# A change to a kernel

A Trainium2 kernel in raw Bass. Each change is traced through the code before it is run; then its result is given, and at the end why.

## The inputs

From the reference program:

~~~python
D_MODEL = 1024
BATCH = 1
SEQ = 256
DEPTH = 2
N_MEM = 256
D_FF = 2816
EPS = 1e-6
GLA_HEADS = 4
GLA_DK = D_MODEL // 2 // GLA_HEADS
GLA_DV = D_MODEL // GLA_HEADS
GLA_GATE_RANK = 16
GLA_GATE_TAU = 16.0
GLA_CHUNK = 64
MLA_HEADS = 8
MLA_Q_RANK = 384
MLA_KV_RANK = 256
MLA_NOPE = 128
MLA_ROPE = 64
MLA_DV = 128
ROPE_BASE = 10000.0
Q_BLOCK = 128
MEM_HEADS = 4
MEM_DH = 128
MEM_Q_WIDTH = MEM_HEADS * MEM_DH
MIX_WIDTH = D_MODEL + MEM_Q_WIDTH
GLA_WIDTHS = (GLA_HEADS * GLA_DK, GLA_HEADS * GLA_DK, GLA_HEADS * GLA_DV,
              GLA_GATE_RANK, GLA_HEADS * GLA_DV, MEM_Q_WIDTH)
GLA_IN = sum(GLA_WIDTHS)
GLA_SPLITS = tuple(int(c) for c in np.cumsum(GLA_WIDTHS)[:-1])
MLA_WIDTHS = (MLA_Q_RANK, MLA_KV_RANK, MLA_ROPE, MEM_Q_WIDTH)
MLA_IN = sum(MLA_WIDTHS)
MLA_SPLITS = tuple(int(c) for c in np.cumsum(MLA_WIDTHS)[:-1])
N_GLA = (DEPTH + 1) // 2
N_MLA = DEPTH // 2
DEPTH_2 = 1
D_MIX = D_MODEL
D_LRU = D_MIX // 2
LRU_HEADS = 8
CONV_WIDTH = 4
LRU_C = 8.0
def setup_inputs(seed=0):
    out = dict(first_inputs(seed))
    for name, value in second_inputs(seed + 1).items():
        if name != "x":
            out[name + "_2"] = value
    return out
def setup_inputs(seed=0):
    import zlib
    import numpy as np
    out = dict(_drawn_inputs(seed))
    spreads = {}
    factors = {'ffn1_norm': 3.083,
     'ffn2_norm': 3.936,
     'mem_norm': 7.709,
     'memq_norm': 8.0,
     'memk_norm': 8.0,
     'gla_out_norm': 4.093,
     'mla_q_norm': 8.0,
     'mla_kv_norm': 8.0,
     'mla_qn_norm': 8.0,
     'mla_qr_norm': 8.0,
     'mla_kn_norm': 8.0,
     'mla_kr_norm': 8.0,
     'norm1_g_2': 4.01,
     'conv_b_2': 3.542,
     'lru_ba_f_2': 29.041,
     'lru_bx_f_2': 27.014,
     'lru_ba_b_2': 33.028,
     'lru_bx_b_2': 21.443,
     'norm2_g_2': 4.974,
     'normf_g_2': 22.856}
    for name, (base, spread) in spreads.items():
        noise = np.random.default_rng([zlib.crc32(name.encode()), seed]).standard_normal(out[name].shape)
        drawn = base * np.exp(spread * noise) if base else spread * noise
        out[name] = __import__('jax').numpy.asarray(drawn.astype(out[name].dtype))
    for name, factor in factors.items():
        out[name] = (out[name] * factor).astype(out[name].dtype)
    return out
~~~

## The kernel

This version passes the check below. Parts that the changes do not touch are left out, as marked.

~~~python
from contextlib import ExitStack
import concourse.bass as bass
from concourse import mybir
import numpy as np
ALU = mybir.AluOpType
ACT = mybir.ActivationFunctionType
AX = mybir.AxisListType
F32 = mybir.dt.float32
F32R = mybir.dt.float32r
BF16 = mybir.dt.bfloat16
I32 = mybir.dt.int32
P = 128
D = 1024
KD = D // P
T = 256
TT = T // P
FF = 2816
EPS = 1e-6
# ... lines 19 to 23 left out
GH, GDK, GDV, GRANK, GC = 4, 128, 256, 16, 64
TAU = 16.0
MH, NOPE, ROPE, MDV = 8, 128, 64, 128
QR, KVR = 384, 256
EH, EDH = 4, 128
MEMW = EH * EDH
CAT = (D + MEMW) // P
DL = 512
CT = DL // P
CONV = 4
LRU_C = 8.0
# ... lines 35 to 41 stand in the diff
MIX_SLOTS = 4
NEG = -1.0e30
VROW = {}
def _pack(names):
    at = 0
    for name, n in names:
        VROW[name] = at
        at += n
    return at
NVA = _pack([("ffn1", 16), ("ffn2", 16), ("mix", 16), ("mem", 16), ("norm1", 8), ("norm2", 8), ("gla_b", 4),
# ... lines 52 to 59 stand in the diff
    i = np.arange(P)
    c[:, C_ID:C_ID + P] = np.eye(P)
    c[:, C_ONES:C_ONES + P] = 1.0
    c[:, C_BLK:C_BLK + P] = (i[:, None] // ROPE) == (i[None, :] // ROPE)
    rot = np.zeros((P, P), np.float32)
    h = ROPE // 2
    for m in range(P):
        if m % ROPE < h:
            rot[m + h, m] = -1.0
        else:
            rot[m - h, m] = 1.0
    c[:, C_ROT:C_ROT + P] = rot
    c[:, C_CAUSAL:C_CAUSAL + P] = np.where(i[None, :] <= i[:, None], 0.0, NEG)
    c[:, C_GMASK:C_GMASK + P] = (i[:, None] // GC == i[None, :] // GC) & (i[:, None] <= i[None, :])
    c[:, C_IOTA:C_IOTA + CAP] = 1.0 + np.arange(CAP)
# ... lines 75 to 80 stand in the diff
    ang = np.arange(T, dtype=np.float32)[:, None] * inv[None, :].astype(np.float32)
    cos, sin = np.cos(ang).T, np.sin(ang).T
    return np.concatenate([np.tile(cos, (4, 1)), np.tile(sin, (4, 1))], axis=1).astype(np.float32)
def fourier_constants():
    n = np.arange(P)
    wd = 2 * np.pi * ((n[:, None] * n[None, :]) % P) / P
    s = np.arange(T)
    ws = 2 * np.pi * ((s[:, None] * s[None, :]) % T) / T
    scale = 1.0 / np.sqrt(T * P)
    cs = np.cos(ws).reshape(TT, P, T).transpose(1, 0, 2).reshape(P, TT * T)
    ss = -np.sin(ws).reshape(TT, P, T).transpose(1, 0, 2).reshape(P, TT * T)
    return np.concatenate([np.cos(wd) * scale, np.sin(wd) * scale, cs, ss], axis=1).astype(np.float32)
def program(nc, A, out):
    ctx = ExitStack()
    with ctx:
        def sem(name):
            return ctx.enter_context(nc.semaphore(name))
# ... lines 98 to 112 left out
        xT = words(KD * T).rearrange("p (k t) -> p k t", k=KD)
        xn = words(TT * D).rearrange("p (t d) -> p t d", t=TT)
# ... lines 115 to 120 left out
        cst = words(NCONST)
        ident, ones = cst[:, C_ID:C_ID + P], cst[:, C_ONES:C_ONES + P]
        blk, rotm = cst[:, C_BLK:C_BLK + P], cst[:, C_ROT:C_ROT + P]
        causal, gmask = cst[:, C_CAUSAL:C_CAUSAL + P], cst[:, C_GMASK:C_GMASK + P].bitcast(I32)
        mean = cst[:, C_MEAN:C_MEAN + P]
        iota, pidx, epsc = cst[:, C_IOTA:C_IOTA + CAP], cst[:, C_PIDX:C_PIDX + 1], cst[:, C_EPS:C_EPS + 1]
        vec = words(NVA + NVB)
        lam8 = words(8)
        small = words(256)
        rrow = words(T)
        x = xnT.rearrange("p k t -> p (k t)").rearrange("p (t d) -> p t d", t=TT)
        sq = xn.rearrange("p t d -> p (t d)")
        xs = sq.rearrange("p (k t) -> p k t", k=KD)
        up_sb = sq[:, 2 * T:4 * T].rearrange("p (j t) -> p j t", j=2)
        rcol = small[:, 28:30]
# ... lines 136 to 148 left out
        def vcol(name, i=0):
            base = VROW[name] + (NVA if name in ("ba_f", "bx_f", "lam_f", "ba_b", "bx_b", "lam_b") else 0)
            return vec[:, base + i:base + i + 1]
        ps = ctx.enter_context(nc.psum_tensor("ps", [P, 8, HALF], F32))
# ... lines 153 to 180 left out
        router_loaded = sem("router_loaded")
# ... lines 182 to 205 left out
        tile_done = sem("tile_done")
        act_out = sem("act_out")
        dve_out = sem("dve_out")
        act_chain = sem("act_chain")
        dve_chain = sem("dve_chain")
# ... lines 211 to 213 left out
        y_bank = sem("y_bank")
        nsq_done = sem("nsq_done")
        sum_done = sem("sum_done")
        rsum_done = sem("rsum_done")
        r_root = sem("r_root")
        r_done = sem("r_done")
# ... lines 220 to 225 stand in the diff
        memT_done = sem("memT_done")
        stored = sem("stored")
        vec_loaded = sem("vec_loaded")
        zero_ready = sem("zero_ready")
        mem_ssq = sem("mem_ssq")
        mem_n = sem("mem_n")
# ... lines 232 to 268 left out
        r_aff = sem("r_aff")
# ... lines 270 to 293 left out
        def plan(name, bnk, eng):
            count[eng] += 1
            where[name] = (len(order), bnk, eng, count[eng])
            order.append(name)
        def done(name):
            return where[name][0] + 1
        def out_of(name):
            _, _, eng, n = where[name]
            return (act_out if eng == "act" else dve_out), n
        def tbank(name):
            return bank(where[name][1])
# ... lines 305 to 364 left out
        for nms, eng in ([(f"qn{2 * pr}", f"qn{2 * pr + 1}", f"qr{pr}"), "both"] for pr in range(MH // 2)):
# ... lines 366 to 412 left out
        for i in range(1, CT):
            plan(f"fo{i}", g % 8, "dve")
            g += 1
        for i in range(CT):
            for t in range(TT):
                plan(f"fa{i}{t}", g % 8, "dve")
# ... lines 419 to 429 stand in the diff
        plan("cum", 3, "dve")
        prev, seen = {}, {}
        for name in order:
            b = where[name][1]
            prev[name] = seen.get(b)
            seen[b] = name
# ... lines 436 to 451 left out
        def mix_slot_free(eng, n):
# ... lines 453 to 474 left out
            eng.wait_ge(tile_done, done(task))
# ... lines 476 to 513 left out
        def mix_hi_part(key):
            kind, i = hi_home[split_no[key]]
            return sq if kind == "squares" else slot(i) if kind == "ring" else view(i, SLOT)
        def view(off, n):
            assert off + n <= ARENA
            return arena[:, off:off + n]
        def flat(ap):
            return ap.rearrange("p a b -> p (a b)")
        def v3(off, a, b):
            return view(off, a * b).rearrange("p (a b) -> p a b", a=a)
        xT_lo = v3(6160, KD, T)
        hid_lo = view(8208, 4 * CW).rearrange("p (b j t) -> p b j t", b=2, j=2)
        PAR = (0, 0, 1, 1)
        def w_hi(f, b, i):
            return view((9232, 0)[1 - b if f == 3 else b] + i * SLOT, SLOT)
# ... lines 529 to 541 left out
        al_T = view(17408, T)
        alow_w = view(17664, KD * GRANK).rearrange("p (k c) -> p k c", k=KD)
        alow_hi = view(18048, KD * GRANK).rearrange("p (k c) -> p k c", k=KD)
        alpha_w = view(8208, GH * GDK)
# ... lines 546 to 551 left out
        gout = view(17792, GDV)
        resetm = memT.rearrange("p k t -> p (k t)")[:, 0:GH * T]
        cq, ckv, krt = v3(9216, 3, T), v3(9984, 2, T), view(10496, T)
        qn_T, qr_T = v3(10752, MH, T), v3(12800, MH // 2, T)
        kn_T = v3(13824, MH, T)
        rope_t = view(17424, 2 * T)
# ... lines 558 to 561 left out
        ul = view(8208, CT * 260).rearrange("p (c t) -> p c t", c=CT)
# ... lines 563 to 565 left out
        fab = view(12320, 8 * T).rearrange("p (i t c) -> p i t c", i=CT, t=TT)
        fc = view(14368, NFOUR)
        lw = view(16252, 16 * P).rearrange("p (m c n) -> p m c n", m=4, c=CT)
        esilu, ehid, ehT = [flat(memhat)[:, i * HALF:(i + 1) * HALF] for i in range(3)]
        xe = flat(memhat)[:, 3 * HALF:3 * HALF + KD * CAP].rearrange("p (k s) -> p k s", k=KD)
        eout = flat(xT)[:, 0:2 * HALF].rearrange("p (h n) -> p h n", h=2)
        E0 = 8 * SLOT
        aff = v3(E0, TT, NE)
        slot_rows = v3(E0 + 32, TT, NE + 1)
        S1 = v3(E0 + 72, TT, CAP)
# ... lines 576 to 586 stand in the diff
            if isinstance(c, int) and c < 2 and f != 2:
                if f:
                    eng.wait_ge(used, NCH * f)
            else:
                eng.wait_ge(used, NCH * f + c - 1)
        def filled(f, c, b):
# ... lines 593 to 601 left out
        def _(sp):
            def w8(w, c0, n):
                return w.rearrange("(k p) n -> p k n", p=P)[:, :, c0:c0 + n]
            def gu_loads(f, c, b):
                L, second = f // 2, f % 2
                wg, wu = [A[f"ffn{second + 1}_w_{n}"][L] for n in ("gate", "up")]
# ... lines 608 to 614 left out
            def dn_load(f, c, b):
                wd = A[f"ffn{f % 2 + 1}_w_down"][f // 2]
# ... lines 617 to 624 left out
            def ffn_loads(f):
                p = PAR[f]
                if f == 0:
# ... lines 628 to 630 left out
                    sp.dma_start(mem_rows, A["mem"][0].rearrange("(t p) d -> p t d", p=P)).then_inc(mem_loaded, 16)
# ... lines 632 to 639 left out
            def mix_loads(n0, n1):
                for n in range(n0, n1):
# ... lines 642 to 648 left out
                    if what.startswith("memkv"):
                        dst, src = s.rearrange("p (k n) -> p k n", k=KD), w8(A["mem_w_kv"][int(what[-1])], i * CW, CW)
                    elif what == "gla":
                        dst, src = s.rearrange("p (k n) -> p k n", k=KD), w8(A["gla_w_in"][0], i, CW)
                    elif what == "mla":
                        dst, src = s.rearrange("p (k n) -> p k n", k=KD)[:, :, 0:i[1]], w8(A["mla_w_in"][0], i[0], i[1])
                        if i[1] < CW:
                            sp.dma_start(s.rearrange("p (k n) -> p k n", k=KD)[:, :, i[1]:CW],
                                         w8(A["mla_w_in"][0], i[0] + P, ROPE)).then_inc(mix_ready[n % MIX_SLOTS], 16)
                    elif what == "uq":
                        w = s[:, 0:3 * 384].rearrange("p (k n) -> p k n", k=3)
                        parts = [(w[:, :, h * NOPE:(h + 1) * NOPE], h * (NOPE + ROPE), NOPE) for h in range(2)]
                        parts += [(w[:, :, 2 * NOPE + h * ROPE:2 * NOPE + (h + 1) * ROPE], h * (NOPE + ROPE) + NOPE, ROPE)
                                  for h in range(2)]
                        for dst, c, width in parts[:-1]:
# ... lines 664 to 687 left out
            sp.dma_start(ident, A["const"][:, C_ID:C_ID + P]).then_inc(ident_loaded, 16)
            for t in range(TT):
                sp.dma_start(xn[:, t, :], A["x"][0][t * P:(t + 1) * P, :]).then_inc(x_loaded[t], 16)
# ... lines 691 to 694 left out
            sp.dma_start(rope_t, A["rope"]).then_inc(rope_loaded, 16)
# ... lines 696 to 699 left out
            for i, key in enumerate(LATE):
                sp.dma_start(mslot(key).rearrange("p (k n) -> p k n", k=KD), w8(A["w_in_2"], key[1] * CW, CW)).then_inc(late_loaded[i], 16)
            mix_loads(NMLA + 5, len(mix_slots))
            sp.wait_ge(dn_used, NFFN * NCH)
            for i in range(12):
                if i == 0:
                    sp.wait_ge(tile_done, done("fo3"))
                if i == 2:
                    sp.wait_ge(lru_in, 1)
                if i == 3:
                    sp.wait_ge(tile_done, done("fb3"))
# ... lines 711 to 795 left out
        def _(pe):
            def begin(name):
                if prev[name] is not None:
                    pe.wait_ge(*out_of(prev[name]))
            def end(ins):
                ins.then_inc(tile_done, 1)
            def fed(n, b):
                pe.wait_ge(xnT_dve, 4 * n + b + 1)
            def mean_square(n, to):
                pe.wait_ge(sum_done, n + 1)
                return pe.matmul(to[:, 0:T], mean, sq[:, 0:T], start=True, stop=True)
            def zero_y():
                for b in range(4, 8):
                    pe.matmul(bank(b), zero_bf[0:1, 0:P], zero_bf[0:1, :], start=True, stop=False,
                              skip_group_check=True)
            def ffn(f):
# ... lines 812 to 817 left out
                def gate_up_first(b):
                    if f:
                        pe.wait_ge(gu_split, NCH * f * 2 + 2)
                    for k in range(KD if f else 0):
                        if k % 2 == 0:
                            fed(n, k // 2)
                        for j in range(2):
                            for i in range(2):
                                y = ps[:, 2 * b + j, i * T:(i + 1) * T]
                                for m, (w_, x_) in enumerate(terms(b, i, j, k)):
                                    ins = pe.matmul(y, w_, x_, start=(k == i == m == 0), stop=(k == KD - 1 and m == 2),
                                                    skip_group_check=True)
# ... lines 830 to 885 left out
            def mem_turn():
                pe.wait_ge(r_done, 1)
# ... lines 888 to 936 left out
            def piece(name):
                _, sq, _, vals, m, _ = pieces[piece_no[name]]
# ... lines 939 to 959 left out
            def head_values(kind, values, h):
# ... lines 961 to 963 left out
                for mt in range(TT):
                    q0 = P if causal_ and mt else 0
                    ins = pe.matmul(tbank(f"{tag}.pv{h}")[:, q0:T], values[:, mt, h * P:(h + 1) * P],
                                    pT[:, h % 2, mt * T + q0:(mt + 1) * T], start=(mt == 0), stop=(mt == 1),
                                    skip_group_check=True)
# ... lines 969 to 1212 left out
            for k in range(KD):
                if k % 2 == 0:
                    fed(6, k // 2)
                for i in range(CT):
# ... lines 1217 to 1221 left out
                    if k == KD - 1:
                        end(ins)
            end(mean_square(6, tbank("R6")))
            def gate_or_four(w, i):
                wt = weights(("win2", (2 if w == "lg" else 4) + i // 2))
                begin(f"{w}{i}")
                end(turned_split(f"{w}{i}", wt, (i % 2) * P, XNT))
# ... lines 1229 to 1232 left out
            for dr in range(2):
                for j, w in enumerate("ri"):
                    for i in range(CT):
                        begin(f"l{w}{dr}{i}")
                        pe.wait_ge(conv_done, i + 1)
                        end(pe.matmul(tbank(f"l{w}{dr}{i}")[:, 0:T], lw[:, 2 * dr + j, i, :], conv[:, i, :],
# ... lines 1239 to 1242 left out
            for i in range(CT):
                pe.wait_ge(*out_of(f"fo{i}"))
                for t in range(TT):
                    begin(f"fa{i}{t}")
                    end(pe.matmul(tbank(f"fa{i}{t}")[:, 0:2 * P], four[:, i, t * P:(t + 1) * P], fc[:, 0:2 * P],
                                  start=True, stop=True))
            for i in range(CT):
                begin(f"fb{i}")
# ... lines 1251 to 1253 left out
                        at = 2 * P + (2 * cs + t) * T
                        ins = pe.matmul(tbank(f"fb{i}")[:, 0:T], fab[:, i, t, cs * P:(cs + 1) * P], fc[:, at:at + T],
                                        start=(cs == 0 and t == 0), stop=(cs == 1 and t == 1))
                end(ins)
            project_out()
            pe.wait_ge(rwg_done, 1)
# ... lines 1260 to 1268 stand in the diff
                for k in range(4):
                    ins = pe.matmul(tbank(f"xr{2 * t + h}")[:, k * P:(k + 1) * P], xT[:, 4 * h + k, t * P:(t + 1) * P],
                                    ident, start=(k == 0), stop=False, skip_group_check=True)
                end(ins)
            def keep_warm(n):
# ... lines 1274 to 1295 stand in the diff
            pe.wait_ge(r_work, 1)
            for t in range(TT):
                ins = pe.transpose(tbank("slt")[:, t * NE:(t + 1) * NE], work[0:NE, t * P:(t + 1) * P],
                                   ident[0:NE, 0:NE])
            end(ins)
            keep_warm(WARM[1])
            begin("cum")
            pe.wait_ge(tri_ready, 1)
            pe.wait_ge(*out_of("slt"))
            for i, (t, m, of) in enumerate(((0, tri, 0), (1, ones, 0), (1, tri, 1))):
                ins = pe.matmul(tbank("cum")[:, t * NE:(t + 1) * NE], m, mask[:, of, :], start=(i == 0), stop=(i != 1),
                                skip_group_check=True)
            end(ins)
            keep_warm(WARM[2])
            for i in range(4):
                pe.wait_ge(*out_of(f"xr{i}"))
            def gather(e, first=False):
                pe.wait_ge(onehot_ready, e + 1)
                for k in range(KD):
                    for t in range(TT):
                        b = bank(2) if first and k >= KD // 2 else bank(1)
                        ins = pe.matmul(b[:, T + k * CAP:T + (k + 1) * CAP], xn[:, t, k * P:(k + 1) * P], S1[:, t, :],
                                        start=(t == 0 and k in (0, KD // 2 if first else 0)), stop=(t == TT - 1),
                                        skip_group_check=True)
# ... lines 1320 to 1322 left out
            def combine(e, h, tiles=range(TT)):
                pe.wait_ge((eo_act, eo_dve)[h], e + 1)
                for t in tiles:
                    ins = pe.matmul(ybank[:, t, h, :], pe_T[:, t, :], eout[:, h, :], start=False, stop=False,
                                    skip_group_check=True)
                    ins.then_inc(y_done if h == 0 or t == 0 else cmb_done, 1)
            def expert(e, n0, q, first=False, third=False):
# ... lines 1330 to 1337 left out
                for i in range(8):
                    half = i // 4
# ... lines 1340 to 1348 left out
                    for kk in range(2):
                        k = 2 * (i % 4) + kk
                        for j in range(NJ):
                            ins = pe.matmul(ps[j * CAP:(j + 1) * CAP, half, :], xe[:, k, :],
# ... lines 1353 to 1400 left out
        def _(act):
            chain = [0]
            def link(ins):
                chain[0] += 1
                ins.then_inc(act_chain, 1)
                act.wait_ge(act_chain, chain[0])
# ... lines 1407 to 1415 left out
            def squares(b):
                act.activation(sq[:, b * 2 * T:(b + 1) * 2 * T], flat(xT[:, 2 * b:2 * b + 2, :]),
                               ACT.Square).then_inc(nsq_done, 1)
            def root(of):
                act.activation(rrow, of, ACT.Sqrt, bias=epsc).then_inc(r_root, 1)
# ... lines 1421 to 1452 left out
            def ffn(f):
# ... lines 1454 to 1457 left out
                if f == 0:
                    act.wait_ge(mem_loaded, 16)
                    for t in range(TT):
                        act.activation(memT[:, 4 * t:4 * t + 4, :], mem_rows[:, t, :], ACT.Square,
                                       accum_out=small[:, 18 + t:19 + t]).then_inc(mem_ssq, 1)
# ... lines 1463 to 1465 left out
                if f == 0:
                    act.wait_ge(mem_ssq, 2)
                    act.activation(small[:, 18:20], small[:, 18:20], ACT.Sqrt, bias=epsc, scale=1.0 / D).then_inc(mem_ssq, 1)
# ... lines 1469 to 1491 left out
            def evac(name, dst, src=None, func=ACT.Copy, **kw):
                if where[name][2] != "act":
                    return
                act.wait_ge(tile_done, done(name))
                src = tbank(name)[:, 0:T] if src is None else src
                act.activation(dst, src, func, **kw).then_inc(act_out, 1)
            def mem_kv(L, n):
                for h in range(EH):
# ... lines 1500 to 1502 left out
                    if h == 2:
                        act.wait_ge(tile_done, done(f"R{n}"))
# ... lines 1505 to 1510 left out
            def piece_squares(name):
                i = piece_no[name]
                _, sq, _, vals, _, _ = pieces[i]
                if i >= 2:
                    act.wait_ge(tile_done, done(pieces[i - 2][0]))
# ... lines 1516 to 1526 left out
            def piece_root(name):
# ... lines 1528 to 1530 left out
                act.activation(rs[:, 0:n], rs[:, 0:n], ACT.Exp, scale=-0.5).then_inc(rs_done, 1)
# ... lines 1532 to 1541 left out
            def head_exp(kind, i):
                tag, n, causal_, _, at, before = kind
                act.wait_ge(mx_done, before + i + 1)
                for t in range(TT):
                    m = (t + 1) * P if causal_ else T
                    ins = act.activation(pp[:, i % 4, t, 0:m], tbank(f"{tag}.sc{i}")[:, t * T:t * T + m], ACT.Exp,
                                         bias=stat(at, i, 0)[:, t:t + 1], accum_out=stat(at, i, 4)[:, t:t + 1])
                ins.then_inc(act_out, 1)
            def head_copy(kind, h):
                tag, n, causal_, _, at, before = kind
                act.wait_ge(tile_done, done(f"{tag}.tr{h}"))
# ... lines 1553 to 1569 left out
            act.dma_start(vec, A["vecs"][:, 0:NVA + NVB]).then_inc(vec_loaded, 16)
# ... lines 1571 to 1581 left out
            act.dma_start(cst[:, P:NCONST], A["const"][:, P:NCONST]).then_inc(const_loaded, 16)
            act.dma_start(alow_w, A["vecs"][:, NVA + NVB:NVEC].rearrange("p (k c) -> p k c", k=KD)).then_inc(alow_loaded, 16)
# ... lines 1584 to 1589 left out
            act.dma_start(alpha_w[0:GRANK, :], A["gla_w_alpha"][0]).then_inc(alpha_loaded, 16)
            act.dma_start(gout, A["gla_out_norm"][0].partition_broadcast(P)).then_inc(gout_loaded, 16)
# ... lines 1592 to 1606 left out
            act.activation(small[:, 20:28], lam8, ACT.Exp, scale=-1.0).then_inc(lam_exp, 1)
            act.activation(bcum, bcum, ACT.Ln, bias=1.0).then_inc(g_ln, 1)
            split_ahead(("gla", 1024 + CW))
            act.wait_ge(g_diff, 2)
            act.activation(qi, bcum, ACT.Exp, scale=1.0 / TAU).then_inc(g_exp, 1)
            act.activation(qe, gt1, ACT.Exp, scale=1.0 / TAU).then_inc(g_exp, 1)
            act.activation(ke, gt1, ACT.Exp, scale=-1.0 / TAU).then_inc(g_exp, 1)
            act.wait_ge(g_diff, 3)
            act.activation(kdec, kdec, ACT.Exp, scale=1.0 / TAU).then_inc(g_exp, 1)
# ... lines 1616 to 1637 left out
            def gla_squares():
                for t in range(TT):
                    for h in range(GH):
# ... lines 1641 to 1643 left out
                        act.activation(gt1[:, h, :], o_rows[:, t, h * GDV:(h + 1) * GDV], ACT.Square,
                                       accum_out=small[:, 32 + 4 * t + h:33 + 4 * t + h]).then_inc(go_ssq, 1)
            def gla_root():
                act.wait_ge(go_ssq, TT * GH)
                act.activation(small[:, 32:40], small[:, 32:40], ACT.Sqrt, bias=epsc, scale=1.0 / GDV).then_inc(go_ssq, 1)
# ... lines 1649 to 1733 left out
            cat_part(1, 5, "m.pv7")
            for s in WOUT[1][:-2]:
                split_ahead(("wout1", s))
            act.wait_ge(wout_used, CAT // 2 + 1)
            split_gu(3, 0, 1)
            feed(5)
# ... lines 1740 to 1746 stand in the diff
                split_mix(("win2", i))
            act.activation(small[:, 46:47], epsc, ACT.Sqrt)
            evac("R6", rrow, func=ACT.Sqrt, bias=epsc)
            for s in WOUT2[:3]:
                split_mix(("wout2", s))
            for dr in range(2):
                r_, i_, a_, b_ = lru_bufs(dr)
                for w, buf, bias in (("r", r_, "ba"), ("i", i_, "bx")):
                    for i in range(CT):
                        evac(f"l{w}{dr}{i}", buf[:, i, :], func=ACT.Sigmoid, bias=vcol(f"{bias}_{'fb'[dr]}", i))
            act.wait_ge(lam_done, 1)
            for dr in range(2):
                r_, i_, a_, b_ = lru_bufs(dr)
                act.wait_ge(*out_of(f"lr{dr}3"))
                for i in range(CT):
                    ins = act.activation(a_[:, i, :], r_[:, i, :], ACT.Exp, scale=lam8[:, 4 * dr + i:4 * dr + i + 1])
            link(ins)
            for dr in range(2):
                r_, i_, a_, b_ = lru_bufs(dr)
                for i in range(CT):
                    ins = act.activation(r_[:, i, :], r_[:, i, :], ACT.Tanh, scale=lam8[:, 4 * dr + i:4 * dr + i + 1])
                ins.then_inc(l_exp, 1)
            def lru_root(dr):
                b_ = lru_bufs(dr)[3]
                act.wait_ge(l_m2, dr + 1)
                act.activation(b_, b_, ACT.Sqrt, scale=-1.0).then_inc(l_root, 1)
# ... lines 1773 to 1776 left out
            act.activation(small[:, 46:47], epsc, ACT.Sqrt)
            for i in range(CT):
                evac(f"fb{i}", hi(mixH)[:, CT + i, :])
                if i == 0:
                    lru_root(1)
            split_mix(("wout2", WOUT2[3]))
# ... lines 1783 to 1793 stand in the diff
                by_k = xn[:, i // 2, :].rearrange("t (k c) -> t k c", k=KD)[:, :, (i % 2) * P // 2:(i % 2 + 1) * P // 2]
                evac(f"xr{i}", by_k, tbank(f"xr{i}").rearrange("t (c k) -> t k c", k=KD),
                     scale=rcol[:, i // 2:i // 2 + 1])
            def expert(e, first):
                act.wait_ge(moe_used, 12 * e + 4)
                act.activation(esilu, bank(0), ACT.Silu).then_inc(es_done, 1)
# ... lines 1800 to 1806 left out
            with act.Fori(1, NE) as e:
                expert(e, False)
            act.activation(small[:, 46:47], epsc, ACT.Sqrt)
            for n, (h, t) in enumerate((h, t) for h in range(2) for t in range(TT)):
                act.wait_ge(*((cmb_done, NE) if h and t else (y_done, 3 * NE - 2 + n)))
                act.activation(xn[:, t, h * HALF:(h + 1) * HALF], ybank[:, t, h, :], ACT.Square,
                               accum_out=small[:, 16 + 2 * h + t:17 + 2 * h + t]).then_inc(ssq_done, 1)
                if h:
                    act.wait_ge(ssq_done, n + 1)
                    act.wait_ge(bias_done, t + 1)
                    ssq = small[:, 18 + t:19 + t]
                    act.activation(ssq, ssq, ACT.Sqrt, bias=small[:, 16 + t:17 + t], scale=1.0 / D).then_inc(root_done, 1)
            for t in range(TT):
                act.wait_ge(z_done, t + 1)
                act.wait_ge(r_done, NFFN + 3 + t)
                act.activation(xn[:, t, 0:HALF], xn[:, t, 0:HALF], ACT.Copy, scale=small[:, 18 + t:19 + t]).then_inc(out_act, 1)
        @block.vector
        def _(dve):
            chain = [0]
            def link(ins):
                chain[0] += 1
                ins.then_inc(dve_chain, 1)
                dve.wait_ge(dve_chain, chain[0])
# ... lines 1830 to 1836 left out
            def take(n, b, factor):
                xs_, y_ = xT[:, 2 * b:2 * b + 2, :], ps[:, 4 + b, :].rearrange("p (k t) -> p k t", k=2)
                if n == 0:
                    dve.wait_ge(x_turned, b + 1)
                    dve.tensor_copy(xs_, y_).then_inc(x_ready, 1)
                else:
                    dve.wait_ge(*y_waits(n)[b])
                    dve.scalar_tensor_tensor(out=xs_, in0=y_, scalar=factor, in1=xs_, op0=ALU.mult,
                                             op1=ALU.add).then_inc(x_ready, 1)
            def feed(n, factor):
                for b in range(4):
                    take(n, b, factor)
                    if b:
                        low(n, b - 1, xT)
                low(n, 3, xT)
            def inverse(n):
                dve.wait_ge(r_root, n + 1)
                return dve.reciprocal(rrow, rrow)
            def normed(n):
                inverse(n).then_inc(dve_out, 1)
                dve.wait_ge(*out_of(f"R{n}"))
                for b in range(4):
                    dve.tensor_tensor(xs[:, 2 * b:2 * b + 2, :], xT[:, 2 * b:2 * b + 2, :],
                                      rrow.unsqueeze(1).broadcast_to([P, 2, T]), ALU.mult).then_inc(xs_done, 1)
# ... lines 1861 to 1899 left out
            def ffn(f):
# ... lines 1901 to 1904 left out
                inverse(n).then_inc(r_done, 1)
                dve.wait_ge(r_done, f + 1)
# ... lines 1907 to 1948 left out
            def evac(name, dst, src=None):
                if where[name][2] != "dve":
                    return
                dve.wait_ge(tile_done, done(name))
                dve.tensor_copy(dst, tbank(name)[:, 0:T] if src is None else src).then_inc(dve_out, 1)
# ... lines 1954 to 1973 left out
            def head_max(kind, i):
                tag, n, causal_, cat0, at, before = kind
                bk = tbank(f"{tag}.sc{i}")
                dve.wait_ge(tile_done, done(f"{tag}.sc{i}"))
                if causal_:
# ... lines 1979 to 1981 left out
                    dve.tensor_reduce(stat(at, i, 0)[:, 1:2], bk[:, T:2 * T], AX.X, ALU.max, negate=True).then_inc(mx_done, 1)
                else:
                    dve.tensor_reduce(stat(at, i, 0), bk.rearrange("p (a c) -> p a c", c=T), AX.X, ALU.max,
                                      negate=True).then_inc(mx_done, 1)
# ... lines 1986 to 2026 left out
            for h in range(GH):
                name = f"la{h}"
                if where[name][2] == "dve":
                    dve.wait_ge(tile_done, done(name))
                    dve.tensor_scalar(gt1[:, h, :], tbank(name)[:, 0:T], vcol("gla_b", h), None,
                                      ALU.add).then_inc(dve_out, 1)
# ... lines 2033 to 2051 left out
            scale = float(GDK) ** -0.5
# ... lines 2053 to 2074 left out
            for t in range(TT):
                dve.wait_ge(tile_done, done(f"gs{t}"))
                dve.copy_predicated(s_T[:, t], gmask.unsqueeze(1).broadcast_to([P, GH, P]),
                                    tbank(f"gs{t}").rearrange("p (h c) -> p h c", h=GH)).then_inc(dve_out, 1)
            def states(n):
                for hp in range(2):
                    name = f"u{n}{hp}"
                    dve.wait_ge(tile_done, done(name))
# ... lines 2083 to 2092 left out
                    ins.then_inc(dve_out, 1)
# ... lines 2094 to 2152 left out
            def squares(name):
# ... lines 2154 to 2157 left out
                dve.wait_ge(tile_done, done(pieces[i - 2][0]))
# ... lines 2159 to 2176 left out
            def turn_k():
                dve.wait_ge(rope_loaded, 16)
                dve.wait_ge(tile_done, done("rkr"))
                dve.tensor_tensor(tmp[:, 0, 0:T], tbank("rkr")[:, 0:T], sin, ALU.mult).then_inc(dve_out, 1)
                link(dve.tensor_tensor(krt, krt, cos, ALU.mult))
                dve.wait_ge(*out_of("rkr"))
                dve.tensor_tensor(krt, krt, tmp[:, 0, 0:T], ALU.add).then_inc(rope_done, 1)
            def turn_q(p):
# ... lines 2185 to 2187 left out
                dve.wait_ge(tile_done, done(f"rq{p}"))
                dve.tensor_tensor(tp, tbank(f"rq{p}").rearrange("p (h t) -> p h t", h=2),
                                  sin.unsqueeze(1).broadcast_to([P, 2, T]), ALU.mult).then_inc(dve_out, 1)
                link(dve.tensor_tensor(q2, q2, cos.unsqueeze(1).broadcast_to([P, 2, T]), ALU.mult))
                dve.wait_ge(*out_of(f"rq{p}"))
                dve.tensor_tensor(q2, q2, tp, ALU.add).then_inc(rope_done, 1)
# ... lines 2194 to 2249 left out
            def scaled(name, dst):
                dve.wait_ge(tile_done, done(name))
                dve.tensor_tensor(dst, tbank(name)[:, 0:T], rrow, ALU.mult).then_inc(dve_out, 1)
            def convolve(i):
                dve.wait_ge(*out_of(f"lx{i}"))
                c = conv[:, i, :]
                link(dve.tensor_scalar(c, ul[:, i, 0:T], vcol("conv_w", i), vcol("conv_b", i), ALU.mult, ALU.add))
                for k in range(1, CONV):
                    ins = dve.scalar_tensor_tensor(out=c, in0=ul[:, i, k:k + T], scalar=vcol("conv_w", 4 * k + i), in1=c,
                                                   op0=ALU.mult, op1=ALU.add)
                    if k < CONV - 1:
                        link(ins)
# ... lines 2262 to 2268 left out
            def one_minus_square(dr):
# ... lines 2270 to 2273 left out
                link(dve.tensor_tensor(flat(b_), flat(a_), flat(a_), ALU.mult))
                dve.scalar_tensor_tensor(out=flat(b_), in0=flat(b_), scalar=1.0, in1=flat(r_), op0=ALU.add,
                                         op1=ALU.mult).then_inc(l_m2, 1)
            def recurrence(dr):
# ... lines 2278 to 2280 left out
                link(dve.tensor_tensor(flat(b_), flat(b_), flat(i_), ALU.mult))
                if dr:
                    four_lows(2, 4)
                for i in range(CT):
# ... lines 2285 to 2289 left out
                    ins = dve.tensor_tensor_scan(o, a1, b1, 0.0, ALU.mult, ALU.add)
                    if i == 0 and not dr:
                        ins.then_inc(lru_in, 1)
                link(ins)
# ... lines 2294 to 2296 left out
            dve.reciprocal(rrow, rrow).then_inc(r_done, 1)
            dve.wait_ge(r_done, NFFN + 1)
# ... lines 2299 to 2321 left out
            link(dve.tensor_tensor(flat(hf), flat(hf), flat(hb), ALU.add))
            dve.wait_ge(gel_done, CT)
            for h in range(2):
                k = slice(2 * h, 2 * h + 2)
                dve.tensor_tensor(gel[:, k, :], hf[:, k, :], gel[:, k, :], ALU.mult).then_inc(lru_full, 1)
            for h in range(2):
                k = slice(2 * h, 2 * h + 2)
                dve.wait_ge(lru_high, h + 1)
# ... lines 2330 to 2355 stand in the diff
            link(dve.reciprocal(small[:, 44:46], small[:, 42:44]))
            dve.tensor_tensor(aff, aff, small[:, 44:46].unsqueeze(2).broadcast_to([P, TT, NE]),
                              ALU.mult).then_inc(r_aff, 1)
            m8 = small[0:NE, 48:56]
            w_, src = work[0:NE, :], tbank("aft")[0:NE, 0:T]
            dve.wait_ge(tile_done, done("aft"))
            for r in range(CAP // 8):
                link(dve.max(m8, src))
                ins = dve.match_replace(w_, m8, src, -1.0)
                if r == 0:
                    ins.then_inc(dve_out, 1)
                    dve.wait_ge(*out_of("aft"))
                elif r < CAP // 8 - 1:
                    link(ins)
# ... lines 2370 to 2372 left out
            dve.wait_ge(tile_done, done("slt"))
            dve.tensor_scalar(flat(mask), tbank("slt")[:, 0:TT * NE], -1.0, None, ALU.is_equal).then_inc(dve_out, 1)
            dve.wait_ge(*out_of("slt"))
            dve.wait_ge(tile_done, done("cum"))
            dve.scalar_tensor_tensor(out=slot_rows[:, :, 0:NE], in0=tbank("cum")[:, 0:TT * NE].rearrange("p (t e) -> p t e", t=TT),
                                     scalar=1.0, in1=mask, op0=ALU.add, op1=ALU.mult).then_inc(dve_out, 1)
            def tokens(e):
                dve.wait_ge(gx_done, e + 1)
                dve.tensor_tensor(xe, bank(1)[:, T:2 * T].rearrange("p (k s) -> p k s", k=KD),
                                  gain2.unsqueeze(2).broadcast_to([P, KD, CAP]), ALU.mult).then_inc(xe_ready, 1)
            def onehot(e):
                dve.tensor_tensor(S1, slot_rows[:, :, bass.ds(e, 1)].broadcast_to([P, TT, CAP]),
                                  iota.unsqueeze(1).broadcast_to([P, TT, CAP]), ALU.is_equal).then_inc(onehot_ready, 1)
# ... lines 2386 to 2408 left out
            dve.tensor_tensor(xe[:, 0:KD // 2, :], bank(1)[:, T:T + T // 2].rearrange("p (k s) -> p k s", s=CAP),
                              gain2[:, 0:KD // 2].unsqueeze(2).broadcast_to([P, KD // 2, CAP]), ALU.mult).then_inc(xe_half, 1)
            dve.wait_ge(gx_done, 1)
            dve.tensor_tensor(xe[:, KD // 2:KD, :], bank(2)[:, T + T // 2:2 * T].rearrange("p (k s) -> p k s", s=CAP),
                              gain2[:, KD // 2:KD].unsqueeze(2).broadcast_to([P, KD // 2, CAP]),
# ... lines 2414 to 2419 left out
            for t in range(TT):
                dve.wait_ge(ssq_done, t + 1)
                dve.tensor_scalar(small[:, 16 + t:17 + t], small[:, 16 + t:17 + t], 1.0 / D, EPS, ALU.mult,
                                  ALU.add).then_inc(bias_done, 1)
                dve.tensor_tensor(xn[:, t, 0:HALF], ybank[:, t, 0, :], normf[:, 0:HALF], ALU.mult).then_inc(z_done, 1)
            for t in range(TT):
                root = small[:, 18 + t:19 + t]
                dve.wait_ge(root_done, t + 1)
                dve.reciprocal(root, root).then_inc(r_done, 1)
                dve.wait_ge(r_done, NFFN + 3 + t)
                dve.scalar_tensor_tensor(out=xn[:, t, HALF:D], in0=ybank[:, t, 1, :], scalar=root, in1=normf[:, HALF:D],
                                         op0=ALU.mult, op1=ALU.mult).then_inc(out_done, 1)
        @block.gpsimd
        def _(pool):
# ... lines 2434 to 2447 left out
            def norm_sum(n):
                for b in range(1, 4):
                    pool.wait_ge(nsq_done, 4 * n + b + 1)
                    pool_link(pool.tensor_tensor(sq[:, 0:2 * T], sq[:, 0:2 * T], sq[:, 2 * b * T:2 * (b + 1) * T], ALU.add))
                pool.tensor_tensor(sq[:, 0:T], sq[:, 0:T], sq[:, T:2 * T], ALU.add).then_inc(sum_done, 1)
# ... lines 2453 to 2462 left out
            for name, n, size in (("memq", 2, EDH), ("qn", 1, NOPE + ROPE), ("qr", 1, NOPE + ROPE)):
                cols = vec[:, VROW[name]:VROW[name] + n]
# ... lines 2465 to 2467 left out
            pool.wait_ge(tile_done, done("mv0.11"))
# ... lines 2469 to 2479 left out
            ins.then_inc(rg_done, 1)
            split_mix(("wout0", WOUT[0][0]))
            norm_sum(2)
            mem_gain(1)
            norm_sum(3)
            norm_sum(4)
# ... lines 2486 to 2491 stand in the diff
                for h in range(2):
                    src = A[name].rearrange("(c h) i j -> h i c j", h=2)[h]
                    pool.dma_start(lw[64 * h:64 * (h + 1), m, :, 64 * h:64 * (h + 1)], src).then_inc(lw_loaded, 16)
            pool.wait_ge(x_ready, 28)
            norm_sum(6)
            pool.memset(ul[:, :, 0:2], 0.0).then_inc(upad, 1)
            pool.memset(ul[:, :, 2 + T:4 + T], 0.0).then_inc(upad, 1)
            for i in range(CT):
                pool.wait_ge(conv_done, i + 1)
            for dr in range(2):
                i_ = lru_bufs(dr)[1]
# ... lines 2503 to 2510 stand in the diff
                    ins = pool.tensor_tensor(sge[:, t, :].rearrange("p (j s) -> p j s", s=CAP),
                                             S1[:, t, :].unsqueeze(1).broadcast_to([P, NJ, CAP]),
                                             aff[:, t, bass.ds(e, 1)].unsqueeze(2).broadcast_to([P, NJ, CAP]), ALU.mult)
                ins.then_inc(sge_ready, 1)
            gates(0)
            with pool.Fori(1, NE) as e:
                pool.wait_ge(tr_done, 2 * e)
                gates(e)
def vectors(v):
# ... lines 2520 to 2523 left out
    top += [np.concatenate([v[k], v[k]], axis=1) for k in ("mla_kr_norm", "mla_qr_norm")]
# ... lines 2525 to 2527 left out
    return np.ascontiguousarray(np.concatenate([np.concatenate(top).T, low_rank], axis=1))
# ... lines 2529 to 2536 left out
w_router_2 w_gate_2 w_up_2 w_down_2 normf_g_2""".split()
def kernel(**inputs):
# ... lines 2539 to 2545 left out
    host.update(const=constants(), rope=rope_constants(), four=fourier_constants(), vecs=vectors(host))
# ... lines 2547 to 2551 left out
    out = nc.dram_tensor("out_0", (1, T, D), F32, kind="ExternalOutput").ap()
# ... lines 2553 to 2555 left out
~~~

## The check

Each version is built for the chip and then run in the instruction-level simulator with its race detector on. The run must end, and the outputs must be finite and agree with the reference within bounds. A version can fail by a data race, a semaphore race, a deadlock, NaN or inf, wrong values, a read of memory that it has not written, or a refusal by the build. The simulator fills memory that was never written with NaN and refuses most reads of bytes that still belong to an earlier tile. The race detector takes semaphore waits and drains, with what follows from them, as order. Queue order serves between TensorE's matmuls and transposes, except in the row-tile case below; on another engine it does not order a compute instruction's write after an earlier compute instruction's read, whatever the distance. It also counts as data races, when nothing orders them, two engines on one PSUM bank and 32-partition quadrant, reads included; two matmuls from different row tiles of one tiling mode into one bank and quadrant; and two Pool instructions in which different Q7 cores both read or both write the same 16 partitions, the cores being counted from each operand's start partition. A wait on an engine's compute instruction covers its earlier compute instructions. Most reads of SBUF or PSUM bytes last written under another tensor's name are refused, padding included.

## Change 1, to the kernel above

~~~diff
--- before.py
+++ after.py
@@ -35,7 +35,7 @@
 NE, CAP, FE = 16, 32, 2048
 WIDES = 10
 RING = 9
-WARM = (4, 2, 3)
+WARM = (8, 2, 3)
 NJ = P // CAP
 SLOT = 2048
 FFN_SLOTS = 6
@@ -52,8 +52,8 @@
              ("memq", 2), ("memk", 2), ("mlaq", 3), ("mlakv", 2), ("qn", 1), ("kn", 1), ("kr", 1), ("qr", 1),
              ("conv_w", 16), ("conv_b", 4)])
 NVB = _pack([("ba_f", 4), ("ba_b", 4), ("bx_f", 4), ("bx_b", 4), ("lam_f", 4), ("lam_b", 4)])
-C_ID, C_ONES, C_BLK, C_ROT, C_CAUSAL, C_GMASK, C_IOTA, C_PIDX, C_EPS, C_MEAN = 0, 128, 256, 384, 512, 640, 768, 800, 801, 802
-NCONST = 930
+C_ID, C_ONES, C_BLK, C_ROT, C_CAUSAL, C_GMASK, C_IOTA, C_PIDX, C_EPS, C_MEAN, C_SEL, C_PART = 0, 128, 256, 384, 512, 640, 768, 800, 801, 802, 930, 947
+NCONST = 979
 NFOUR = 256 + 2 * T + 2 * T
 def constants():
     c = np.zeros((P, NCONST), np.float32)
@@ -75,6 +75,8 @@
     c[:, C_PIDX] = 1.0 + i % CAP
     c[:, C_EPS] = EPS
     c[:, C_MEAN:C_MEAN + P] = 1.0 / D
+    c[:, C_SEL:C_SEL + NE + 1] = (i % CAP)[:, None] == np.arange(NE + 1)[None, :]
+    c[:, C_PART + NE] = 1.0 / D
     return c
 def rope_constants():
     inv = (np.float32(1.0) / (np.float32(10000.0) ** (np.arange(0, ROPE, 2, dtype=np.float32) / np.float32(ROPE))))
@@ -220,6 +222,9 @@
         xs_done = sem("xs_done")
         x_turned = sem("x_turned")
         rwg_done = sem("rwg_done")
+        rw_zero = sem("rw_zero")
+        r_eps = sem("r_eps")
+        mhalf_set = sem("mhalf_set")
         gel_done = sem("gel_done")
         xnT_act = sem("xnT_act")
         xnT_dve = sem("xnT_dve")
@@ -419,11 +424,11 @@
                 g += 1
         for i in range(CT):
             plan(f"fb{i}", i, "act")
-        plan("R7", 3, "act")
         plan("lo", 0, "dve")
+        plan("ls", 3, "dve")
         plan("xr0", 4, "act")
+        plan("xr1", 5, "act")
         plan("aft", 1, "dve")
-        plan("xr1", 5, "act")
         plan("xr2", 6, "act")
         plan("xr3", 7, "act")
         plan("slt", 2, "dve")
@@ -576,11 +581,14 @@
         sge = v3(E0 + 136, TT, P)
         pe_T = v3(E0 + 392, TT, P)
         work = view(E0 + 648, T)
+        parts = view(E0 + 648, T)
         mask = v3(E0 + 904, TT, NE)
         tri = view(E0 + 936, P)
-        rw = blk.rearrange("p (k e) -> p k e", k=KD)
+        rw = cst[:, C_BLK:C_BLK + 2 * P].rearrange("p (k e) -> p k e", k=KD)
+        sel, mean_part = cst[:, C_SEL:C_SEL + NE + 1], cst[:, C_PART:C_PART + CAP]
         normf = flat(memT)[:, D:2 * D]
-        gain2 = rotm[:, 0:KD]
+        gain2 = small[:, 240:240 + KD]
+        mhalf = small[:, 248:248 + TT]
         mem_rows = slot(8).rearrange("p (t d) -> p t d", t=TT)
         block = ctx.enter_context(nc.Block())
         def after(eng, used, f, c):
@@ -1260,9 +1268,15 @@
             def logits(b):
                 pe.wait_ge(x_ready, 4 * 7 + b + 1)
                 for k in (2 * b, 2 * b + 1):
-                    for t in range(TT):
-                        ins = pe.matmul(tbank("lo")[:, t * NE:(t + 1) * NE], xT[:, k, t * P:(t + 1) * P], rw[:, k, :],
-                                        start=(k == t == 0), stop=(k == KD - 1), skip_group_check=True)
+                    g = k % 4 * CAP
+                    pe.matmul(tbank("lo")[g:g + CAP, 0:T], rw[:, k, :], xT[:, k, :], start=(k < 4), stop=False,
+                              skip_group_check=True)
+            def mean_squares(b):
+                pe.wait_ge(nsq_done, 4 * 7 + b + 1)
+                for k in (2 * b, 2 * b + 1):
+                    g = k % 4 * CAP
+                    ins = pe.matmul(tbank("lo")[g:g + CAP, 0:T], mean_part, sq[:, k * T:(k + 1) * T], start=False,
+                                    stop=(k >= 4), skip_group_check=True)
                 return ins
             def rows_back(t, h):
                 begin(f"xr{2 * t + h}")
@@ -1274,22 +1288,26 @@
                 for _ in range(n):
                     pe.matmul(bank(0)[:, 0:P], ident, ident, start=True, stop=True)
             begin("lo")
-            for b in range(3):
-                logits(b)
-            begin("R7")
-            pe.wait_ge(sum_done, 8)
+            logits(0)
+            logits(1)
+            mean_squares(0)
+            mean_squares(1)
+            logits(2)
+            mean_squares(2)
+            logits(3)
+            end(mean_squares(3))
+            begin("ls")
+            pe.wait_ge(*out_of("lo"))
             for t in range(TT):
-                for half in range(2):
-                    ins = pe.matmul(tbank("R7")[:, t:t + 1], sq[:, half * T + t * P:half * T + (t + 1) * P], mean[:, 0:1],
-                                    start=(t == half == 0), stop=(half == 1), skip_group_check=True)
+                ins = pe.matmul(tbank("ls")[:, t * (NE + 1):(t + 1) * (NE + 1)], parts[:, t * P:(t + 1) * P], sel,
+                                start=(t == 0), stop=True, skip_group_check=True)
             end(ins)
-            end(logits(3))
             rows_back(0, 0)
+            rows_back(0, 1)
             pe.wait_ge(r_aff, 1)
             for t in range(TT):
                 ins = pe.transpose(tbank("aft")[0:NE, t * P:(t + 1) * P], aff[:, t, :], ident)
             end(ins)
-            rows_back(0, 1)
             rows_back(1, 0)
             rows_back(1, 1)
             keep_warm(WARM[0])
@@ -1740,7 +1758,8 @@
             ffn(3)
             feed(6)
             act.dma_start(fc, A["four"]).then_inc(four_loaded, 16)
-            act.dma_start(rw, A["w_router_2"].rearrange("(k p) e -> p k e", p=P)).then_inc(router_loaded, 16)
+            act.wait_ge(rw_zero, 1)
+            act.dma_start(rw[:, :, 0:NE], A["w_router_2"].rearrange("(k p) e -> p k e", p=P)).then_inc(router_loaded, 16)
             act.dma_start(gain2, A["norm2_g_2"].rearrange("(p k) -> p k", k=KD)).then_inc(gain2_loaded, 16)
             act.dma_start(normf, A["normf_g_2"].partition_broadcast(P)).then_inc(normf_loaded, 16)
             for i in range(2, 6):
@@ -1783,11 +1802,11 @@
             for h in range(2):
                 act.wait_ge(lru_full, h + 1)
                 act.activation(hi(mixH)[:, 2 * h:2 * h + 2, :], gel[:, 2 * h:2 * h + 2, :], ACT.Copy).then_inc(lru_high, 1)
+            act.activation(small[:, 46:47], epsc, ACT.Exp)
             feed(7, late=False)
-            evac("R7", rcol, tbank("R7")[:, 0:TT], ACT.Sqrt, bias=epsc)
             act.wait_ge(r_max, 1)
             for t in range(TT):
-                ins = act.activation(aff[:, t, :], tbank("lo")[:, t * NE:(t + 1) * NE], ACT.Exp, scale=rcol[:, t:t + 1],
+                ins = act.activation(aff[:, t, :], tbank("ls")[:, t * (NE + 1):t * (NE + 1) + NE], ACT.Exp, scale=rcol[:, t:t + 1],
                                      bias=small[:, 40 + t:41 + t], accum_out=small[:, 42 + t:43 + t])
             ins.then_inc(r_exp, 1)
             for i in range(4):
@@ -2330,26 +2349,14 @@
                 dve.tensor_tensor(hi(mixT)[:, k, :], gel[:, k, :], as32(mixH)[:, k, :], ALU.subtract).then_inc(lru_out, 1)
             split_mix(("wout2", WOUT2[3]))
             dve.tensor_scalar(tri, causal, -1.0, None, ALU.is_lt).then_inc(tri_ready, 1)
-            def add_squares(b):
-                dve.wait_ge(nsq_done, 4 * 7 + b + 1)
-                ins = dve.tensor_tensor(sq[:, 0:2 * T], sq[:, 0:2 * T], sq[:, 2 * b * T:2 * (b + 1) * T], ALU.add)
-                if b < 3:
-                    link(ins)
-                else:
-                    ins.then_inc(sum_done, 1)
-            take(7, 0, 1.0)
-            take(7, 1, 1.0)
-            take(7, 2, 1.0)
-            add_squares(1)
-            take(7, 3, 1.0)
-            add_squares(2)
-            add_squares(3)
-            dve.wait_ge(*out_of("R7"))
-            dve.reciprocal(rcol, rcol).then_inc(r_done, 1)
-            dve.wait_ge(tile_done, done("lo"))
-            dve.tensor_reduce(small[:, 40:42], tbank("lo")[:, 0:TT * NE].rearrange("p (t e) -> p t e", t=TT), AX.X, ALU.max,
-                              negate=True).then_inc(dve_out, 1)
-            dve.wait_ge(*out_of("lo"))
+            for b in range(4):
+                take(7, b, 1.0)
+            evac("lo", parts)
+            both = tbank("ls")[:, 0:TT * (NE + 1)].rearrange("p (t e) -> p t e", t=TT)
+            dve.wait_ge(tile_done, done("ls"))
+            dve.tensor_scalar(rcol.unsqueeze(2), both[:, :, NE:NE + 1], EPS, None, ALU.add).then_inc(r_eps, 1)
+            dve.tensor_reduce(small[:, 40:42], both[:, :, 0:NE], AX.X, ALU.max, negate=True).then_inc(dve_out, 1)
+            dve.wait_ge(*out_of("ls"))
             dve.wait_ge(r_done, NFFN + 2)
             dve.tensor_tensor(small[:, 40:42], small[:, 40:42], rcol, ALU.mult).then_inc(r_max, 1)
             dve.wait_ge(r_exp, 1)
@@ -2486,6 +2493,7 @@
             split_mix(("wout1", WOUT[1][0]))
             split_mix(("wout1", WOUT[1][1]))
             norm_sum(5)
+            pool.memset(rw, 0.0).then_inc(rw_zero, 1)
             pool.memset(lw.rearrange("p m c n -> p (m c n)"), 0.0).then_inc(lw_zero, 1)
             pool.wait_ge(lw_zero, 1)
             for m, name in enumerate(("lru_wa_f_2", "lru_wx_f_2", "lru_wa_b_2", "lru_wx_b_2")):
@@ -2503,8 +2511,12 @@
                 pool.wait_ge(*out_of(f"li{dr}3"))
                 pool.tensor_tensor(flat(i_), flat(i_), flat(conv), ALU.mult).then_inc(l_ic, 1)
             pool.wait_ge(router_loaded, 16)
-            pool.tensor_tensor(rw, rw, vec[:, VROW["norm2"]:VROW["norm2"] + KD].unsqueeze(2).broadcast_to([P, KD, NE]),
+            pool.tensor_tensor(rw[:, :, 0:NE], rw[:, :, 0:NE], vec[:, VROW["norm2"]:VROW["norm2"] + KD].unsqueeze(2).broadcast_to([P, KD, NE]),
                                ALU.mult).then_inc(rwg_done, 1)
+            pool.memset(mhalf, -0.5).then_inc(mhalf_set, 1)
+            pool.wait_ge(mhalf_set, 1)
+            pool.wait_ge(r_eps, 1)
+            pool.tensor_tensor(rcol, rcol, mhalf, ALU.pow).then_inc(r_done, 1)
             def gates(e):
                 pool.wait_ge(onehot_ready, e + 1)
                 for t in range(TT):
~~~

### Trace

1. The hunks in diff order.
   - `WARM[0]` goes from 4 to 8.
   - `C_SEL`=930 and `C_PART`=947 are added, `NCONST`=979, and `constants()` fills both.
   - Semaphores `rw_zero`, `r_eps`, `mhalf_set` are added.
   - Plan: `R7` is dropped, `ls` (bank 3, dve) is added, and `xr1` moves ahead of `aft`.
   - Views: `parts` lies over `work`, `rw` becomes 8x32, `gain2` is small 240:248, `mhalf` is small 248:250.
   - PE: column-group logits and `mean_squares`, then `ls`, then `rows_back(0, 1)` earlier.
   - ACT: a wait on `rw_zero`, a router DMA into `rw[:, :, 0:NE]`, a dummy Exp, no `R7` evacuation, and Exp reading `ls`.
   - DVE: `add_squares` and the reciprocal are removed; `evac("lo", parts)`, an EPS add and a reduce over `ls` come in.
   - Pool: a memset of `rw`, a product over `rw[:, :, 0:NE]`, a memset of `mhalf`, and a `pow` on `rcol`.

2. Constants. `sel` has 17 columns, 930 to 946. `mean_part` has 32, 947 to 978, so the end is 979 = `NCONST`. Only column `C_PART + 16` is nonzero, 1/1024. The load `cst[:, P:NCONST]` covers both. `cst` grows by 49 words, 196 bytes a partition. The total that `words` may hand out is in omitted lines, and the growth is small.

3. Shape of `rw`. It is 256 words from 256 to 511, the old blk and rot blocks, viewed as k=8, e=32. Does the memset overwrite `blk` or `rotm` while the MLA code still needs them? It follows `norm_sum(5)`, whose waits on `nsq_done` reach 24. Those squares follow the x update of norm 5, which needs the layer-1 output projection and so every rotation and norm matmul of layer 1. The chain PE, DVE, ACT, Pool is made of waits. No WAR is open on what is printed.

4. Filling of `rw`. Pool memsets everything and increments `rw_zero`; ACT has `act.wait_ge(rw_zero, 1)` before the DMA into columns 0:16 of each k. Pool then has `pool.wait_ge(router_loaded, 16)` and scales 0:16 in place, incrementing `rwg_done`; PE waits for it. Columns 16:32 are zeros, so nothing unwritten is read. ACT reaches this wait after `feed(6)`, and Pool passes `norm_sum(5)` long before, so no cycle forms.

5. Logits by hand. k=0: g=0, output partitions 0:32, columns 0:256, start True. k=3: g=96, start True. k=4: g=0, start False. k=7: g=96. Each quadrant sees one start, and the Trainium skill's PSUM page puts the clearing at bank x quadrant, so k=1's start leaves quadrant 0 alone. Each operand has K=128, hence no different row tiles; column tiles 0, 32, 64, 96 may share a bank. `mean_squares(0)` and `(1)` come after `logits(1)`, so all four starts precede any `start=False`. Stops fall at k=4..7, each after its quadrant's last logits matmul. Row 16 of a group receives the squares divided by D; the other rows receive zeros from `mean_part`.

6. Squares. `nsq_done` at 4*7+b+1 = 29..32 guards `sq[:, k*T:(k+1)*T]`, the 2T-wide blocks `squares(b)` writes. Could the later write of `xn` by the `xr` evacuations hit these reads? ACT waits for `tile_done` of `xr0`, which PE issues after `lo`. Closed.

7. `sum_done` loses its eighth increment. The only wait for 8 went with `R7`; `mean_square(6)` needs 7, which Pool gives. Closed.

8. `parts` occupies 17032 to 17287. It lies within `lw` (16252 to 18299), whose reads by the gate matmuls ended before the projection that precedes `lo`. DVE writes it after `tile_done` of `lo`. PE waits `out_of("lo")` before `ls`. DVE later writes `work` only after `tile_done` of `aft`, past `ls`. `tri` at 17320 does not overlap. The expert slots in the arena end at 16384.

9. `ls` maths. lhsT is `parts[:, t*P:(t+1)*P]` (128x128), and rhs `sel` picks partition%32 == e, so the output is tokens x 17, the sum over four groups. t=0 starts at columns 0:17; t=1 at 17:34 has start False, bits clear, so it overwrites. Correct.

10. Task order. Plan: lo, ls, xr0, xr1, aft, xr2, xr3, slt, cum. PE ends: lo, ls, xr0, xr1, aft, xr2, xr3, slt, cum. DVE increments `dve_out` for lo (`evac`), ls (reduce), aft, slt, cum; ACT for the xr tasks in order. The counts agree. `begin("xr1")` on bank 5: `logits(3)` already waited `x_ready` 32, so `take(7, 1)` has read that bank.

11. Bank 3. ACT's Exp reads `ls` while `out_of("ls")` counts only DVE's reduce. Could `cum`, also bank 3, overwrite or collide? PE waits `r_aff`, which follows `r_exp`, before `aft` and so before `cum`. Closed. DVE waits `r_exp` meanwhile. `keep_warm(8)` writes bank 0 after `out_of("lo")` and after `r_aff`; DVE then reads bank 1, a different bank.

12. `rcol`. DVE writes ms+EPS with shapes [P,2,1] on both sides and increments `r_eps`. Pool waits for it and applies pow -0.5 from SBUF operands, legal for its memory; the Trainium skill does not say whether `pow` is accepted there. `mhalf` is set and waited for. Its increment takes `r_done` to NFFN+2, after DVE's NFFN+1 and before DVE's NFFN+3, since DVE waits for NFFN+2 between. No wait can be met by another increment. DVE then multiplies; ACT reads `rcol` after `r_max`.

13. Pool position. Before `r_eps` Pool needs only `router_loaded` and the gate products; DVE waits for Pool's `pow` only after incrementing `r_eps`. `gates(0)` follows and needs `onehot_ready`, which comes later. No deadlock.

14. Columns 240 to 249 of `small`. Known uses are 16 to 56, plus `stat`, whose columns are in omitted lines. The `gain2` DMA is issued after `feed(6)`, when all attention is finished; nothing printed touches these columns later. The waits before the `gain2` reads stand in omitted lines as before.

15. Dummy Exp writes `small[:, 46:47]`. The last dummy Sqrt precedes `lru_root(1)`, whose increment leads through DVE to `lru_full`, waited for here. Ordered, and nobody reads the column. `Square` in `feed(7)` stays valid.

16. Weighing. Numerics, counts, PSUM starts and orders all close. The riskiest new access is PE's second use of bank 3 for `cum` against ACT's read of `ls`, closed by `pe.wait_ge(r_aff, 1)`. What remains is the omitted layout of `small` and the acceptance of Pool's `pow`. The forecast is a pass.

Verdict before the run: it passes the check (chance of passing: 83 in 100).

### Result

The version passed the check. It also gave the right result on a Trainium2 chip.

## Why change 1 passed

A near version failed with a data race:

~~~text
PsumBankConflict: PSUM bank conflict (core 0): PE WRITE(ps) and the earlier DVE READ(ps) both use PSUM bank 1, partitions 0-31, and nothing orders them: the earlier instruction is DVE instruction #840 and engine PE is only synchronized with DVE instructions through #839.
Prior Instruction I-10526 : DVE Max wait:S[tile_done]>=228 out=[dt.float32@keep_set+13464:[[13952, 16], [1, 8]]] in=[dt.float32@ps_set+512:[[4096, 16], [1, 256]]]  update:S[dve_chain]++1
[cut]
~~~

From that version to this one:

~~~diff
--- before.py
+++ after.py
@@ -428,6 +428,6 @@
         plan("ls", 3, "dve")
         plan("xr0", 4, "act")
+        plan("xr1", 5, "act")
         plan("aft", 1, "dve")
-        plan("xr1", 5, "act")
         plan("xr2", 6, "act")
         plan("xr3", 7, "act")
~~~

The easiest break is the order behind `tile_done`. `done(name)` is the position in the plan plus one, while PE adds one per `end(ins)` in its own issue order. A wait on a task covers it only if PE ends that task no later than its place in the plan.

The change moves `rows_back(0, 1)` ahead of the `aft` transposes. Moving `plan("xr1", 5, "act")` ahead of `plan("aft", 1, "dve")` keeps the count right: xr1 takes 228 and aft 229, so `dve.wait_ge(tile_done, done("aft"))` needs the transposes.

The near version left `aft` before `xr1`, so aft was 228, and xr1's end supplied that count. Its message shows this: the DVE Max waits for `tile_done` >= 228 and reads bank 1 while PE's write there is unordered. PE is synchronized with DVE through #839, likely the `r_aff` multiply, since PE waits for `r_aff` and Max #840 is the next DVE instruction. The PE instruction is not named; it is likely the `aft` transpose.

The kernel before the change had `aft` before `xr1` in both orders. The deciding rule, that a count covers a task only if PE ends it no later than its place in the plan, comes from the code. The bank conflict comes from the message, and the Trainium skill's PSUM page agrees. The near version on a chip: not run.

The trace in hindsight. Step 10 decided it: it lists both orders, lo, ls, xr0, xr1, aft, xr2, xr3, slt, cum, and finds them equal. Step 16 ranks bank 3 as the riskiest access, but the near version broke at bank 1, on the order step 10 had checked. 

Step 12's doubt whether Pool accepts `pow` is settled by the build, the simulator and the chip run. Step 14 rested on left-out lines for the columns of `stat` and the waits before the `gain2` reads; step 2 rested on them for the total that `words` may hand out. Step 13's claim of no deadlock also leans on left-out DVE lines. The pass shows no fault there.

To carry over. When a change moves a PE task whose completion is counted on one shared semaphore, compare the planned order with the order of the `end(...)` calls task by task. A swap in only one of them lets another task's increment meet the wait.
